# A change to a kernel

A Trainium2 kernel in raw Bass. Each change is traced through the code before it is run; then its result is given, and at the end why.

## The inputs

From the reference program:

~~~python
D_MODEL = 1024
BATCH = 1
SEQ = 128
DEPTH = 2
DEC_BATCH = 1
DEC_SEQ = 128
PAST_LEN = 128
GRID_W = 64
N_EVEN = (DEPTH + 1) // 2
N_ODD = DEPTH // 2
N_MOD = 6
EPS = 1e-6
H_A = 4
DH_A = 64
W_A = H_A * 2 * DH_A
Q_BLOCK = 128
ROPE_BASE = 10000.0
AXIS_FREQS = DH_A // 4
H_B = 4
DK_B = 128
DV_B = 128
W_B = H_B * DV_B
CONV_K = 5
DELTA_CHUNK = 64
IN_EVEN = 3 * W_A + 4 * W_B + 4 * H_B
W_C = D_MODEL
C_GROUPS = 4
C_CHUNK = 128
N_GROUPS = 4
E_PER_GROUP = 8
N_EXPERTS = N_GROUPS * E_PER_GROUP
TOP_K = 2
D_EXPERT = 256
kernel_name = "hybrid_diff_deltanet_gmlp_hmoe_prefix_step"
_drawn_inputs = setup_inputs
def setup_inputs(seed: int = 0) -> dict:
    key = jax.random.key(seed)
    ks = iter(jax.random.split(key, 40))
    nrm = lambda shape, s: jax.random.normal(next(ks), shape, jnp.float32) * s
    gain = lambda shape: 1.0 + nrm(shape, 0.1)
    d = D_MODEL
    return {
        "x_prompt": nrm((BATCH, SEQ, d), 1.0),
        "x_sample": nrm((DEC_BATCH, DEC_SEQ, d), 1.0),
        "cache_k": nrm((DEC_BATCH, N_EVEN, PAST_LEN, H_A, 2 * DH_A), 1.0),
        "cache_v": nrm((DEC_BATCH, N_EVEN, PAST_LEN, H_A, 2 * DH_A), 1.0),
        "state_fwd": nrm((DEC_BATCH, N_EVEN, H_B, DK_B, DV_B), 0.1),
        "state_bwd": nrm((DEC_BATCH, N_EVEN, H_B, DK_B, DV_B), 0.1),
        "c": nrm((DEC_BATCH, d), 1.0),
        "c_ctx": nrm((d,), 1.0),
        "norm_mix": gain((DEPTH, d)),
        "norm_ffn": gain((DEPTH, d)),
        "w_mod": nrm((DEPTH, d, N_MOD * d), d ** -0.5),
        "b_mod": nrm((DEPTH, N_MOD * d), 0.02),
        "w_in_even": nrm((N_EVEN, d, IN_EVEN), d ** -0.5),
        "conv_w": nrm((N_EVEN, CONV_K, 3 * W_B), CONV_K ** -0.5),
        "a_log": jnp.log(jax.random.uniform(next(ks), (N_EVEN, 2, H_B), jnp.float32, 1.0, 16.0)),
        "dt_bias": jnp.log(jnp.expm1(jax.random.uniform(next(ks), (N_EVEN, 2, H_B), jnp.float32, 0.001, 0.1))),
        "delta_norm": gain((N_EVEN, DV_B)),
        "lam_q": nrm((N_EVEN, 2, DH_A), 0.1),
        "lam_k": nrm((N_EVEN, 2, DH_A), 0.1),
        "subln": gain((N_EVEN, 2 * DH_A)),
        "w_out_even": nrm((N_EVEN, W_A + W_B, d), (W_A + W_B) ** -0.5),
        "w_in_odd": nrm((N_ODD, d, 2 * W_C), d ** -0.5),
        "sgu_ln_g": gain((N_ODD, W_C)),
        "sgu_ln_b": nrm((N_ODD, W_C), 0.02),
        "w_spatial": nrm((N_ODD, C_GROUPS, C_CHUNK, C_CHUNK), C_CHUNK ** -0.5),
        "b_spatial": 1.0 + nrm((N_ODD, C_GROUPS, C_CHUNK), 0.1),
        "w_out_odd": nrm((N_ODD, W_C, d), W_C ** -0.5),
        "w_router_group": nrm((DEPTH, d, N_GROUPS), d ** -0.5),
        "b_router_group": nrm((DEPTH, N_GROUPS), 0.01),
        "w_router_expert": nrm((DEPTH, d, N_EXPERTS), d ** -0.5),
        "b_router_expert": nrm((DEPTH, N_EXPERTS), 0.01),
        "w_exp_gate": nrm((DEPTH, N_EXPERTS, d, D_EXPERT), d ** -0.5),
        "w_exp_up": nrm((DEPTH, N_EXPERTS, d, D_EXPERT), d ** -0.5),
        "w_exp_down": nrm((DEPTH, N_EXPERTS, D_EXPERT, d), D_EXPERT ** -0.5),
        "final_norm": gain((d,)),
    }
def setup_inputs(seed=0):
    import zlib
    import numpy as np
    out = dict(_drawn_inputs(seed))
    spreads = {}
    factors = {'b_router_group': 4.215, 'sgu_ln_b': 2.808, 'b_router_expert': 2.669}
    for name, (base, spread) in spreads.items():
        noise = np.random.default_rng([zlib.crc32(name.encode()), seed]).standard_normal(out[name].shape)
        drawn = base * np.exp(spread * noise) if base else spread * noise
        out[name] = jnp.asarray(drawn.astype(out[name].dtype))
    for name, factor in factors.items():
        out[name] = (out[name] * factor).astype(out[name].dtype)
    return out
~~~

## The kernel

This version passes the check below. Parts that the changes do not touch are left out, as marked.

~~~python
import numpy as np
from contextlib import ExitStack
import concourse.bass as bass
from concourse import mybir
F32 = mybir.dt.float32
I32 = mybir.dt.int32
ALU = mybir.AluOpType
ACT = mybir.ActivationFunctionType
AX = mybir.AxisListType
P = 128
D = 1024
KT = D // P
NB = 2
T = NB * P
DEPTH = 2
N_MOD = 6
MT = N_MOD * KT
EPS = 1e-6
H = 4
DH = 64
WA = H * P
LAM_INIT = 0.8 - 0.6
CONV_K = 5
IN_EVEN = 3 * WA + 4 * WA + 4 * H
NG, EG = 4, 8
NE = NG * EG
FE = 256
CAP = 64
PAIRS = NE // 2
LEVELS = 7
RING = 6
SLOT = 4096
BIG = 1e30
OVF = 8
# ... lines 35 to 43 left out
C_EPS = C_J8 + OVF
C_LEV = C_EPS + 2
NC_COLS = C_LEV + 2 * LEVELS * P
V_BMOD = 0
V_NMIX = V_BMOD + DEPTH * MT
# ... lines 49 to 55 left out
def shape_constants():
# ... lines 57 to 72 left out
    pos = np.stack([tok // 64, tok % 64], -1).astype(np.float32)
# ... lines 74 to 84 left out
class Semaphores:
    def __init__(self, sem):
# ... lines 87 to 124 left out
        self.ld_attn = sem("ld_attn")
        self.ld_const = sem("ld_const")
        self.ld_levels = sem("ld_levels")
        self.ld_odd = sem("ld_odd")
        self.ld_router = sem("ld_router")
        self.ld_small = sem("ld_small")
# ... lines 131 to 134 left out
        self.m_gat = sem("m_gat")
        self.m_hid = sem("m_hid")
        self.m_p = sem("m_p")
        self.m_sg = sem("m_sg")
        self.m_td = sem("m_td")
        self.m_turn = sem("m_turn")
        self.m_xg0 = sem("m_xg0")
        self.m_xg1 = sem("m_xg1")
        self.m_yr0 = sem("m_yr0")
        self.m_yr1 = sem("m_yr1")
# ... lines 145 to 161 left out
        self.t_mod = sem("t_mod")
# ... lines 163 to 179 left out
        self.used = sem("used")
        self.v_a = sem("v_a")
# ... lines 182 to 205 left out
        self.v_mod = sem("v_mod")
# ... lines 207 to 215 left out
        self.v_xn = sem("v_xn")
        self.v_xt = sem("v_xt")
        self.v_y = sem("v_y")
class FurtherSemaphores:
    def __init__(self, sem, l):
# ... lines 221 to 223 left out
        self.f_pe = sem(f"f_pe{l}")
        self.f_vpre = sem(f"f_vpre{l}")
        self.f_w = sem(f"f_w{l}")
def build(nc, I, O):
    ctx = ExitStack()
    with ctx:
        def sem(name):
            return ctx.enter_context(nc.semaphore(name))
        S = Semaphores(sem)
        FS = [FurtherSemaphores(sem, l) for l in range(DEPTH)]
        full = [ctx.enter_context(nc.semaphore(f"slot_full{i}")) for i in range(RING)]
        def sb(name, shape, dt=F32):
            return ctx.enter_context(nc.sbuf_tensor(name, shape, dt))
        ring = sb("ring", [P, RING, SLOT])
        xT = sb("xT", [P, KT, NB, P])
        hT = sb("hT", [P, KT, NB, P])
        const = sb("const", [P, NC_COLS])
        cols = sb("cols", [P, NV])
        condT = sb("condT", [P, NB, KT])
        modT = sb("modT", [P, DEPTH * MT, NB])
        mulA = sb("mulA", [P, 2 * DEPTH, KT, NB])
        rstd = sb("rstd", [P, T])
        wab = sb("wab", [P, KT, 4 * H])
        wrt = sb("wrt", [P, DEPTH, KT, NG + NE])
        brt = sb("brt", [P, DEPTH, NG + NE])
        mrow = wrt[:, :, :, :].rearrange("p l k n -> p (l k n)")[:, 0:512]
        small = sb("small", [P, 512])
        route_i = sb("route_i", [1, DEPTH, 16], I32)
# ... lines 252 to 273 left out
        def bcast_mid(v, n):
            return v.unsqueeze(1).to_broadcast([P, n, v.shape[1]])
        def bcast_last(v, n):
            return v.unsqueeze(2).to_broadcast([P, v.shape[1], n])
        bank = [psum[:, b, :] for b in range(8)]
        def heads(v):
            return v.rearrange("p (h n) -> p h n", h=H)
# ... lines 281 to 293 left out
        ckv = part(E0 + 10848, (2, WA))
# ... lines 295 to 317 left out
        xg = part(2048, (KT, 2 * CAP))
        hid = part(3072, (FE,))
        sg = part(3328, (FE,))
        turned = part(3584, (4, P))
        hidT = turned[:, 0:2, :]
        pgT = turned[:, 2:4, :].rearrange("p a n -> p (a n)")
        yr = part(4608, (KT, P))
        Pm = part(5888, (NB, 2 * CAP))
# ... lines 326 to 334 left out
        pos = part(R0 + 392, (NB, NE + 2))
        gat = part(R0 + 460, (NB, NE + 2))
# ... lines 337 to 355 left out
        alog = small[:, 96:104]
        dtb = small[:, 104:112]
# ... lines 358 to 364 left out
        lamq = small[:, 192:320]
        lamk = small[:, 320:448]
# ... lines 367 to 385 left out
        moe_at = [len(stream)]
# ... lines 387 to 395 left out
        wi0 = I["w_in_even"][0].rearrange("(k p) n -> p k n", p=P)
# ... lines 397 to 402 left out
        def chunk_full(eng, name):
            c = index[name]
            eng.wait_ge(full[c % RING], 32 * (c // RING + 1))
# ... lines 406 to 408 left out
        def _(sp):
            def load(c, slot, halves):
                if c is not None and c >= RING:
                    sp.wait_ge(S.used, c - RING + 1)
                for dst, src in halves:
                    sp.dma_start(dst, src).then_inc(full[slot], 16)
            def moe_layer(l):
                wg = I["w_exp_gate"][l].rearrange("(i e) (p k) f -> i e p (k f)", e=4, k=KT)
                wu = I["w_exp_up"][l].rearrange("(i e) (p k) f -> i e p (k f)", e=4, k=KT)
                wd = I["w_exp_down"][l].rearrange("(i e) (a p) n -> i e p a n", e=4, a=2)
                with sp.Fori(0, PAIRS // 2) as i:
                    for u in range(2):
                        for e in range(2):
                            c = moe_at[l] + 3 * u + e
                            sp.wait_ge(S.used, i * 6 + (c - RING + 1))
                            s = c % RING
                            sp.dma_start(ring[:, s, 0:2048], wg[i, 2 * u + e]).then_inc(full[s], 16)
                            sp.dma_start(ring[:, s, 2048:4096], wu[i, 2 * u + e]).then_inc(full[s], 16)
                        c = moe_at[l] + 3 * u + 2
                        sp.wait_ge(S.used, i * 6 + (c - RING + 1))
                        s = c % RING
                        for e in range(2):
                            dst = ring[:, s, 2048 * e:2048 * e + 2048].rearrange("p (a n) -> p a n", a=2)
                            sp.dma_start(dst, wd[i, 2 * u + e]).then_inc(full[s], 16)
            def moe_further(l):
                f = FS[l]
                wg = I["w_exp_gate"][l].rearrange("e (p k) f -> e p (k f)", k=KT)
                wu = I["w_exp_up"][l].rearrange("e (p k) f -> e p (k f)", k=KT)
                wd = I["w_exp_down"][l].rearrange("e (a p) n -> e p a n", a=2)
                end = moe_at[l] + 3 * PAIRS
                sp.wait_ge(S.v_route, l + 1)
# ... lines 440 to 453 stand in the diff
                    sp.nop()
            sp.dma_start(const[:, 0:C_LEV], I["consts"][:, 0:C_LEV]).then_inc(S.ld_const, 16)
            sp.dma_start(vec1[0:DEPTH * MT, :], I["b_mod"].rearrange("l (m p) -> (l m) p", p=P)).then_inc(S.ld_vec, 16)
            sp.dma_start(vec1[96:112, :], I["norm_mix"].rearrange("l (m p) -> (l m) p", p=P)).then_inc(S.ld_vec, 16)
            sp.dma_start(vec1[112:120, :], I["c_ctx"].rearrange("(m p) -> m p", p=P)).then_inc(S.ld_vec, 16)
            sp.dma_start(vec1[120:128, :], I["c"][0].rearrange("(m p) -> m p", p=P)).then_inc(S.ld_vec, 16)
            c = 0
            while c < len(stream):
                kind = stream[c][0]
                if kind == "moe":
                    moe_layer(stream[c][1])
                    moe_further(stream[c][1])
                    c += 3 * PAIRS
                    continue
                s = c % RING
# ... lines 469 to 474 left out
                dst = slot_kn(s)
# ... lines 476 to 478 left out
            for half in range(2):
                for t in range(NB):
                    sp.wait_ge([S.v_fin, S.a_fin][t], half + 1)
                    sp.dma_start(y[t][:, half * 512:half * 512 + 512], yrow[:, t, half * 512:half * 512 + 512]).then_inc(S.stored, 16)
            sp.wait_ge(S.stored, 16 * 8)
        @block.tensor
        def _(pe):
            mm = nc.tensor.matmul
            def used(ins):
                ins.then_inc(S.used, 1)
# ... lines 489 to 491 left out
            nc.tensor.transpose(bank[0][:, P:P + 86], vec2[0:86, :], const[0:86, C_ID:C_ID + 86]).then_inc(S.t_vec, 1)
# ... lines 493 to 499 left out
            def mod_chunk(l, j):
                s = chunk_full(pe, ("mod", l, j))
                w = slot_kn(s)
                g, at = l * MODC // 4 + j // 4, j % 4 * P
                if g > 0 and at == 0:
                    pe.wait_ge(S.a_mrow, g)
                for k in range(KT):
                    for m in range(4):
                        last = mm(bank[7][32 * m:32 * m + NB, at:at + P], condT[:, :, k], w[:, k, m * P:(m + 1) * P],
                                  start=(k == 0), stop=(k == KT - 1))
                used(last)
            def mod_turn(g):
                pe.wait_ge(S.a_mrow, g + 1)
                if g > 0:
                    pe.wait_ge(S.v_mod, g)
                for j in range(4):
                    last = nc.tensor.transpose(bank[6][:, j * P:(j + 1) * P], mrow[:, j * P:(j + 1) * P], ident)
                last.then_inc(S.t_mod, 1)
# ... lines 518 to 526 stand in the diff
                        if k == 0:
                            pe.wait_ge(S.a_sq, 1)
                    elif k % 2 == 0:
# ... lines 530 to 535 left out
                        pe.wait_ge(S.a_sq, SQ0[n] + 2 * t + k // 4 + 1)
                    last = mm(bank[b][:, t * P:(t + 1) * P], ones, sq[:, k, t * P:(t + 1) * P], start=(k == 0), stop=(k == KT - 1))
                last.then_inc(S.t_ms, 1)
# ... lines 539 to 545 stand in the diff
                for t in range(NB):
                    for k in range(KT):
                        if n == 0 and t == 0 and k % 4 == 0:
                            h_ready(1, k // 4)
                        last = mm(bank[2 * n + t], hT[:, k, t, :], w[:, k, :], start=(k == 0), stop=(k == KT - 1))
                    if t == 0:
                        last.then_inc(S.t_qkv, 1)
                used(last)
            for u in range(8):
# ... lines 555 to 562 left out
                for c2 in range(2):
                    m = (u % 2) * 2 + c2
                    for k in range(KT):
                        last = mm(bank[b][:, c2 * T:(c2 + 1) * T], w[:, k, m * P:(m + 1) * P], hT[:, k, :, :],
# ... lines 567 to 571 left out
            pe.wait_ge(S.ld_small, 16 * 5)
# ... lines 573 to 579 left out
            for n in range(5):
# ... lines 581 to 583 left out
                if n == 4:
                    pe.wait_ge(S.ld_attn, 32)
# ... lines 586 to 651 left out
            pe.wait_ge(S.v_mod, 5)
# ... lines 653 to 743 left out
            pe.wait_ge(S.v_mod, 6)
# ... lines 745 to 785 left out
            def moe(l):
                n = 2 * l + 2
                pe.wait_ge(S.ld_router, 16 * 6)
# ... lines 789 to 814 left out
            def experts_up(s0, s1, sem, n):
                for k in range(KT):
                    for e in range(2):
                        w = ring[:, (s0, s1)[e], :].rearrange("p (a k f) -> p k a f", a=2, k=KT)[:, k, :, :]
                        last = mm(bank[0][e * CAP:(e + 1) * CAP, :], xg[:, k, e * CAP:(e + 1) * CAP], w,
                                  start=(k == 0), stop=(k == KT - 1))
                last.then_inc(sem, n)
# ... lines 822 to 827 left out
            def experts_down(half, s):
                for a in range(2):
                    for e in range(2):
                        base = e * 2048 + a * D + half * 512
                        last = mm(bank[1 + half][e * CAP:(e + 1) * CAP, :], hidT[:, a, e * CAP:(e + 1) * CAP],
                                  ring[:, s, base:base + 512], start=(a == 0), stop=(a == 1))
                return last
# ... lines 835 to 839 left out
            def moe_experts(l):
                n0 = l * PAIRS
                q0 = l * (PAIRS + 1)
                pe.wait_ge(S.a_hr, 2 * l + 2)
                pe.wait_ge(S.v_hr, 2 * l + 2)
                for b in range(4):
                    mm(bank[4 + b], zeros[:, 512:640], zeros[:, 0:512], start=True, stop=True, skip_group_check=True)
                pe.wait_ge(S.v_pos, l + 1)
                pe.wait_ge(S.m_p, 2 * q0 + 1)
                gather(0, 3, S.m_gat)
                gather(1, 0, S.m_gat)
                with pe.Fori(0, PAIRS // 2) as i:
                    for u in range(2):
                        c = moe_at[l] + 3 * u
                        s0, s1, s2 = c % RING, (c + 1) % RING, (c + 2) % RING
                        n = n0 + u
                        q = q0 + u
                        pe.wait_ge(S.m_xg0, i * 2 + (q + 1))
                        pe.wait_ge(S.m_xg1, i * 2 + (q + 1))
                        pe.wait_ge(full[s0], i * 32 + 32 * (c // RING + 1))
                        pe.wait_ge(full[s1], i * 32 + 32 * ((c + 1) // RING + 1))
                        experts_up(s0, s1, S.used, 2)
                        pe.wait_ge(S.m_yr0, i * 2 + (q + 1))
                        pe.wait_ge(S.m_yr1, i * 2 + (q + 1))
                        scatter()
                        pe.wait_ge(S.m_hid, i * 2 + (n + 1))
                        pe.wait_ge(S.m_p, i * 4 + (2 * q + 2))
                        turn(S.m_turn)
                        pe.wait_ge(S.m_p, i * 4 + (2 * q + 3))
                        gather(0, 3, S.m_gat)
                        pe.wait_ge(S.m_td, i * 2 + (n + 1))
                        gather(1, 0, S.m_gat)
                        pe.wait_ge(full[s2], i * 32 + 32 * ((c + 2) // RING + 1))
                        experts_down(0, s2).then_inc(S.m_dn, 1)
                        used(experts_down(1, s2))
                pe.wait_ge(S.m_yr0, (l + 1) * (PAIRS + 1))
                pe.wait_ge(S.m_yr1, (l + 1) * (PAIRS + 1))
# ... lines 877 to 888 stand in the diff
                        gather(1, 0, f.f_pe)
# ... lines 890 to 901 stand in the diff
                with pe.Else():
                    pe.nop()
                mm(bank[0][:, 0:16], zeros[:, 512:640], zeros[:, 0:16], start=True, stop=True).then_inc(S.t_fin, 1)
            moe(0)
            moe_experts(0)
            moe_further(0)
            mean_square(3, sqo, 1)
            for j in range(2):
                s = chunk_full(pe, ("in1", 2 + j))
                w = slot_kn(s)
                for t in range(NB):
                    for k in range(KT):
                        if j == 0 and t == 0 and k % 4 == 0:
                            h_ready(3, k // 4)
                        last = mm(bank[4 + 2 * j + t], hT[:, k, t, :], w[:, k, :], start=(k == 0), stop=(k == KT - 1))
                    if t == 0:
                        last.then_inc(S.t_v, 1)
                used(last)
# ... lines 920 to 946 left out
            moe_experts(1)
            moe_further(1)
            mean_square(5, sqf, 1)
            for half in range(2):
                pe.wait_ge(S.v_last, half + 1)
                for t in range(NB):
                    for k in range(4):
                        last = nc.tensor.transpose(bank[2 + 2 * t + half][:, k * P:(k + 1) * P], hT[:, half * 4 + k, t, :], ident)
                    last.then_inc(S.t_last, 1)
        @block.scalar
        def _(act):
            A = nc.scalar.activation
            act.dma_start(vec2[0:16, :], I["norm_ffn"].rearrange("l (m p) -> (l m) p", p=P)).then_inc(S.ld_vec, 16)
            act.dma_start(vec2[16:24, :], I["final_norm"].rearrange("(m p) -> m p", p=P)).then_inc(S.ld_vec, 16)
            act.dma_start(vec2[24:84, :], I["conv_w"][0].rearrange("j (m p) -> (j m) p", p=P)).then_inc(S.ld_vec, 16)
            act.dma_start(vec2[84:85, :], I["delta_norm"]).then_inc(S.ld_vec, 16)
# ... lines 963 to 978 stand in the diff
                act.wait_ge(S.a_chain, count[0])
                A(dst, dst, ACT.Exp, scale=-0.5).then_inc(ev, 1)
            count = [0]
            def squares(n, sq, k0, k1, t0, t1):
                A(sq[:, k0:k1, t0 * P:t1 * P], xT[:, k0:k1, t0:t1, :].rearrange("p k t n -> p k (t n)"), ACT.Square).then_inc(S.a_sq, 1)
            def modulate(n, l, shift, k0, k1, t):
                for k in range(k0, k1):
                    last = A(hT[:, k, t, :], hT[:, k, t, :], ACT.Identity, scale=mulA[:, n - 1, k, t:t + 1],
                             bias=modT[:, l * MT + shift + k, t:t + 1])
                last.then_inc(S.a_h, 1)
            def root_mean(n, b, t0, t1):
# ... lines 990 to 996 stand in the diff
            def mod_row(g):
                act.wait_ge(S.used, index[("mod", g // 3, 4 * (g % 3) + 3)] + 1)
                if g > 0:
                    act.wait_ge(S.t_mod, g)
                A(mrow, bank[7], ACT.Copy).then_inc(S.a_mrow, 1)
            act.wait_ge(S.v_cols, 1)
            A(condT[:, :, :].rearrange("p t k -> p (t k)"), cols[:, V_COND:V_COND + NB * KT], ACT.Silu).then_inc(S.a_silu_c, 1)
# ... lines 1004 to 1013 stand in the diff
                A(qkvt[:, 1, n * WA:(n + 1) * WA], bank[2 * n + 1], ACT.Copy).then_inc(S.a_qkv, 1)
            act.wait_ge(S.g_set, 2)
            for u in (1, 3, 5):
                act.wait_ge(S.used, index[("in0", 3 + u // 2)] + 1)
                A(raw[:, 2 * u:2 * u + 2, :, 2:P + 2].rearrange("p c t n -> p (c t) n"),
                  bank[u].rearrange("p (c n) -> p c n", n=P), ACT.Copy).then_inc(S.a_cv, 1)
            for u in (6, 7):
                if u == 6:
                    act.wait_ge(S.t_cv, 4)
                else:
                    act.wait_ge(S.used, index[("in0", 6)] + 1)
# ... lines 1025 to 1033 left out
            A(alog, alog, ACT.Exp).then_inc(S.a_e1, 1)
# ... lines 1035 to 1096 left out
            for l in range(DEPTH):
                act.dma_start(wrt[:, l, :, 0:NG], I["w_router_group"][l].rearrange("(k p) n -> p k n", p=P)).then_inc(S.ld_router, 16)
                act.dma_start(wrt[:, l, :, NG:], I["w_router_expert"][l].rearrange("(k p) n -> p k n", p=P)).then_inc(S.ld_router, 16)
# ... lines 1100 to 1105 left out
            for g in range(2):
# ... lines 1107 to 1110 left out
                act.dma_start(out[0, 0].rearrange("h k v -> k h v"), heads(g_Lt[g])).then_inc(S.stored, 16)
# ... lines 1112 to 1117 left out
            def moe(l):
                n = 2 * l + 2
                for t in range(NB):
# ... lines 1121 to 1124 left out
                    act.wait_ge(S.v_xn, 2 * (n - 1) + t + 1)
                    modulate(n, l, 3 * KT, 4, KT, t)
                if l == 0:
                    act.dma_start(wsp[:, :, :], I["w_spatial"][0].rearrange("g p q -> p g q")).then_inc(S.ld_odd, 16)
                    act.dma_start(bsp, I["b_spatial"][0].partition_broadcast(P)).then_inc(S.ld_odd, 16)
                    act.dma_start(lng, I["sgu_ln_g"][0].partition_broadcast(P)).then_inc(S.ld_odd, 16)
                    act.dma_start(lnb, I["sgu_ln_b"][0].partition_broadcast(P)).then_inc(S.ld_odd, 16)
# ... lines 1132 to 1142 left out
            def moe_experts(l):
                n0, q0 = l * PAIRS, l * (PAIRS + 1)
                act.wait_ge(S.g_set, 2)
                A(yr[:, 0:4, :], bcast_mid(ones, 4), ACT.Copy, scale=0.0).then_inc(S.m_yr0, 1)
                act.wait_ge(S.m_gat, 2 * q0 + 2)
                A(xg[:, 4:8, :], heads(bank[0]), ACT.Copy).then_inc(S.m_xg1, 1)
                with act.Fori(0, PAIRS // 2) as i:
                    for u in range(2):
                        n, q = n0 + u, q0 + u
                        c = moe_at[l] + 3 * u
                        act.wait_ge(S.used, i * 6 + (c + 2))
                        A(sg, bank[0][:, 0:FE], ACT.Silu).then_inc(S.m_sg, 1)
                        act.wait_ge(S.m_turn, i * 2 + (n + 1))
                        A(turned, heads(bank[0]), ACT.Copy).then_inc(S.m_td, 1)
                        act.wait_ge(S.m_gat, i * 4 + (2 * q + 4))
                        A(xg[:, 4:8, :], heads(bank[0]), ACT.Copy).then_inc(S.m_xg1, 1)
                        act.wait_ge(S.m_dn, i * 2 + (n + 1))
                        A(yr[:, 0:4, :], heads(bank[1]), ACT.Copy).then_inc(S.m_yr0, 1)
            def moe_further(l):
                f = FS[l]
                act.wait_ge(S.v_route, l + 1)
                n = act.value_load(route_i[0:1, l, 0:1], min_val=0, max_val=OVF // 2)
                with act.If(n > 0):
                    with act.Fori(0, n) as i:
                        act.wait_ge(f.f_pe, i * 6 + 3)
                        A(xg[:, 4:8, :], heads(bank[0]), ACT.Copy).then_inc(f.f_act, 1)
                        act.wait_ge(f.f_pe, i * 6 + 4)
                        A(sg, bank[0][:, 0:FE], ACT.Silu).then_inc(f.f_act, 1)
                        act.wait_ge(f.f_pe, i * 6 + 5)
                        A(turned, heads(bank[0]), ACT.Copy).then_inc(f.f_act, 1)
                        act.wait_ge(f.f_pe, i * 6 + 6)
                        A(yr[:, 0:4, :], heads(bank[1]), ACT.Copy).then_inc(f.f_act, 1)
                with act.Else():
                    act.nop()
# ... lines 1177 to 1194 left out
            for n in range(4):
# ... lines 1196 to 1198 left out
                else:
                    act.wait_ge(S.used, index[("in1", 2 + j)] + 1)
                A(vtk[:, t, j * 512:(j + 1) * 512], bank[4 + n], ACT.Gelu_apprx_tanh).then_inc(S.a_gv, 1)
            for b in range(4):
                if b % 2 == 0:
                    act.wait_ge(S.t_u, b // 2 + 1)
                else:
                    act.wait_ge(S.used, index[("in1", b // 2)] + 1)
# ... lines 1207 to 1220 left out
        def _(pool):
# ... lines 1222 to 1224 left out
            pool.wait_ge(S.ld_levels, 16)
            for lev in range(1, LEVELS):
                for g in range(4):
# ... lines 1228 to 1231 left out
                    nc.gpsimd.tensor_tensor(heads(g_B[g]), heads(g_Lt[g]), bcast_mid(level(g % 2, lev), H), ALU.mult).then_inc(S.g_bm, 1)
# ... lines 1233 to 1237 left out
        def _(dve):
# ... lines 1239 to 1246 left out
            for b in (0, 1):
                dve.wait_ge(S.t_x, b + 1)
                V.tensor_copy(xT[:, b * 4:b * 4 + 4, 0, :], heads(bank[1 + b])).then_inc(S.v_xt, 1)
            dve.wait_ge(S.v_cols, 1)
            def modulation(g):
                dve.wait_ge(S.t_mod, g + 1)
                a = g * 16
                V.tensor_tensor(modT[:, a:a + 16, :].rearrange("p (j m) t -> p j m t", m=4),
                                bank[6].rearrange("p (j m x) -> p j m x", j=4, m=4)[:, :, :, 0:NB],
                                cols[:, V_BMOD + a:V_BMOD + a + 16].rearrange("p (j m) -> p j m", m=4).unsqueeze(3).to_broadcast([P, 4, 4, NB]),
                                ALU.add).then_inc(S.v_mod, 1)
# ... lines 1258 to 1266 stand in the diff
                                           modT[:, l * MT + shift + k, t:t + 1], ALU.mult, ALU.add)
# ... lines 1268 to 1281 stand in the diff
                V.tensor_copy(qkvt[:, 0, n * WA:(n + 1) * WA], bank[2 * n]).then_inc(S.v_qkv, 1)
            dve.wait_ge(S.g_set, 2)
            for u in (0, 2, 4):
# ... lines 1285 to 1289 left out
            link(V.tensor_tensor(rtmp.rearrange("p (a n) -> p a n", n=DH), qk.rearrange("p (a n) -> p a n", n=DH),
                                 bcast_mid(const[:, C_COS:C_COS + DH], 16), ALU.mult))
            sinv = const[:, C_SIN:C_SIN + DH].rearrange("p (x s f) -> p x s f", x=2, s=2)
# ... lines 1293 to 1301 left out
            for j in range(CONV_K):
                for ch in range(12):
# ... lines 1304 to 1307 left out
                    else:
                        dve.wait_ge(S.v_conv, 12 * (j - 1) + ch + 1)
                        ins = V.scalar_tensor_tensor(convT[:, ch, :, :], src, tap, convT[:, ch, :, :], ALU.mult, ALU.add)
# ... lines 1311 to 1314 left out
            dve.wait_ge(S.ld_small, 16 * 5)
# ... lines 1316 to 1323 left out
            V.tensor_reduce(lame, lamq.rearrange("p (a n) -> p a n", a=2), AX.X, ALU.add).then_inc(S.v_abx, 1)
# ... lines 1325 to 1348 left out
            for t in range(NB):
                dve.wait_ge(S.a_ors, t + 1)
                V.scalar_tensor_tensor(hT[:, 0:H, t, :], heads(bank[1 + 3 * t]), subl, heads(ors[t]), ALU.mult, ALU.mult).then_inc(S.v_mixed, 1)
            modulation(3)
            dve.wait_ge(S.ld_levels, 16)
# ... lines 1354 to 1363 left out
            for pair in range(2):
                for g in (2 * pair, 2 * pair + 1):
# ... lines 1366 to 1375 left out
                    V.tensor_tensor(heads(g_D[g]), heads(g_D[g]), bcast_mid(tri[d], H), ALU.mult).then_inc(S.v_dd, 1)
                for g in (2 * pair, 2 * pair + 1):
# ... lines 1378 to 1385 left out
                    V.tensor_tensor(heads(g_DT[g]), bcast_mid(ident, H), heads(g_DT[g]), ALU.subtract).then_inc(S.v_dt0, 1)
# ... lines 1387 to 1403 left out
            dve.wait_ge(S.v_mod, 6)
# ... lines 1405 to 1409 left out
            for g in range(4):
                t = g // 2
                if t == 0:
                    V.tensor_tensor(heads(g_X[g]), heads(vtok[:, 0, :]), bcast_last(beta[:, g * H:(g + 1) * H], P), ALU.mult).then_inc(S.v_r, 1)
                else:
# ... lines 1415 to 1417 left out
                    V.tensor_tensor(heads(g_X[g]), heads(g_X[g]), bcast_last(beta[:, g * H:(g + 1) * H], P), ALU.mult).then_inc(S.v_r, 1)
            dve.wait_ge(S.a_kd, 1)
            for g in range(2):
                V.tensor_tensor(heads(g_D[g]), heads(ktok), bcast_last(ekd[:, g * H:(g + 1) * H], P), ALU.mult).then_inc(S.v_kd, 1)
            for t in range(NB):
                dve.wait_ge(S.a_ors, NB + t + 1)
                link(V.scalar_tensor_tensor(g_X[t], bank[6 + t], cols[:, V_DN:V_DN + 1], g_X[2 + t], ALU.mult, ALU.mult))
                V.tensor_tensor(hT[:, H:2 * H, t, :], heads(g_X[t]), gateT[:, :, t, :], ALU.mult).then_inc(S.v_mixed, 1)
            def residual(name, l, t):
                for half in range(2):
                    if t == 0:
                        dve.wait_ge(S.t_wo, 2 * l + half + 1)
                    else:
                        dve.wait_ge(S.used, index[(name, half)] + 1)
# ... lines 1432 to 1435 left out
            def add_scaled(src, b, at):
                for m in (2 * b, 2 * b + 1):
                    for t in range(NB):
                        o = (m % 2) * T + t * P
                        ins = V.scalar_tensor_tensor(xT[:, m, t, :], src[:, o:o + P], modT[:, at + m, t:t + 1],
                                                     xT[:, m, t, :], ALU.mult, ALU.add)
                return ins
            def moe(l):
                n = 2 * l + 2
                for t in range(NB):
                    residual(["out0", "out1"][l], l, t)
                    dve.wait_ge(S.a_rstd, MS0[n] + t + 1)
                    dve.wait_ge(S.v_a, 4)
                    V.tensor_tensor(hT[:, :, t, :], xT[:, :, t, :], bcast_mid(rstd[:, t * P:(t + 1) * P], KT), ALU.mult).then_inc(S.v_xn, 1)
                    dve.wait_ge(S.v_xn, 2 * (n - 1) + t + 1)
# ... lines 1451 to 1459 left out
                V.tensor_tensor(ge, gl, bcast_last(gm, NG), ALU.subtract).then_inc(S.v_rexp, 1)
# ... lines 1461 to 1500 left out
                link(V.tensor_tensor(gat[:, :, 0:NE], oh1, oh2, ALU.add))
                dve.wait_ge(S.t_pos, l + 1)
                link(V.tensor_tensor(pos[:, :, 0:NE], bank[0][:, 0:64].rearrange("p (t e) -> p t e", t=2), msk, ALU.mult))
# ... lines 1504 to 1510 left out
                for r in range(1, OVF // 2):
                    link(V.scalar_tensor_tensor(ovs[:, 1:2], ovs[:, 0:1], 2.0 * r, ovs[:, 1:2], ALU.is_gt, ALU.add))
                V.tensor_copy(route_i[0:1, l, 0:1], ovs[0:1, 1:2]).then_inc(S.v_route, 1)
            def one_hot(dst, positions):
                return V.tensor_tensor(dst.rearrange("p t (e s) -> p t e s", e=2),
                                       const[:, C_SLOT:C_SLOT + CAP].unsqueeze(1).unsqueeze(1).to_broadcast([P, 2, 2, CAP]),
                                       positions.unsqueeze(3).to_broadcast([P, 2, 2, CAP]), ALU.is_equal)
            def weighted(gates):
                return V.tensor_tensor(PG.rearrange("p t (e s) -> p t e s", e=2), Pm.rearrange("p t (e s) -> p t e s", e=2),
# ... lines 1520 to 1551 stand in the diff
                with dve.If(n > 0):
                    pre = [0]
                    def flink(ins):
# ... lines 1555 to 1563 left out
                    flink(V.tensor_tensor(lej, bcast_mid(upto, OVF), bcast_last(const[:, C_J8:C_J8 + OVF], NE), ALU.is_le))
                    ex, exc, rj, en = ovs[:, 8:16], ovs[:, 16:24], ovs[:, 24:32], ovs[:, 32:40]
                    flink(V.tensor_reduce(ex, lej, AX.X, ALU.add))
                    flink(V.tensor_tensor(tj, lej, bcast_mid(nov, OVF), ALU.mult))
                    flink(V.tensor_reduce(exc, tj, AX.X, ALU.add))
                    flink(V.tensor_tensor(rj, const[:, C_J8:C_J8 + OVF], exc, ALU.subtract))
                    flink(V.tensor_scalar(rj, rj, float(CAP), float(CAP), ALU.mult, ALU.add))
                    flink(V.tensor_scalar(en, ex, -1.0, float(NE), ALU.mult, ALU.add))
                    flink(V.tensor_tensor(lej, bcast_mid(const[:, C_E32:C_E32 + NE], OVF), bcast_last(en, NE), ALU.is_equal))
                    for t in range(NB):
                        flink(V.tensor_tensor(tj, lej, bcast_mid(pos[:, t, 0:NE], OVF), ALU.mult))
                        flink(V.tensor_reduce(pos2[:, t, :], tj, AX.X, ALU.add))
                        flink(V.tensor_tensor(tj, lej, bcast_mid(gat[:, t, 0:NE], OVF), ALU.mult))
                        flink(V.tensor_reduce(gat2[:, t, :], tj, AX.X, ALU.add))
# ... lines 1578 to 1584 stand in the diff
                        dve.wait_ge(f.f_dve, i * 5 + 1)
                        weighted(gat2[:, :, bass.ds(i * 2, 2)]).then_inc(f.f_dve, 1)
                        dve.wait_ge(f.f_pe, i * 6 + 2)
                        V.tensor_copy(xg[:, 0:4, :], heads(bank[3])).then_inc(f.f_dve, 1)
                        dve.wait_ge(f.f_act, i * 4 + 2)
                        hidden(f.f_dve)
                        dve.wait_ge(f.f_pe, i * 6 + 6)
                        V.tensor_copy(yr[:, 4:8, :], heads(bank[2])).then_inc(f.f_dve, 1)
                with dve.Else():
                    dve.nop()
# ... lines 1595 to 1598 left out
            moe_experts(0)
            moe_further(0)
# ... lines 1601 to 1637 left out
def kernel(**inputs):
# ... lines 1639 to 1643 left out
    ins = {n[3:]: nc.dram_tensor(n, a.shape, mybir.dt.from_np(a.dtype), kind="ExternalInput").ap() for n, a in arrays.items()}
# ... lines 1645 to 1648 left out
~~~

## The check

Each version is built for the chip and then run in the instruction-level simulator with its race detector on. The run must end, and the outputs must be finite and agree with the reference within bounds. A version can fail by a data race, a semaphore race, a deadlock, NaN or inf, wrong values, a read of memory that it has not written, or a refusal by the build. The simulator fills memory that was never written with NaN and refuses most reads of bytes that still belong to an earlier tile.

## Change 1, to the kernel above

~~~diff
--- before.py
+++ after.py
@@ -440,14 +440,15 @@
                 n = sp.value_load(route_i[0:1, l, 0:1], min_val=0, max_val=OVF // 2)
                 with sp.If(n > 0):
                     sp.wait_ge(f.f_idx, 1)
-                    sp.wait_ge(S.used, end)
+                    sp.wait_ge(S.used, end - RING + 3)
+                    sp.sem_inc(f.f_pe, 1)
                     with sp.Fori(0, n) as i:
                         sp.wait_ge(f.f_pe, i * 6 + 1)
                         for e in range(2):
                             x = sp.value_load(route_i[0:1, l, bass.ds(i * 2 + (1 + e), 1)], min_val=0, max_val=NE - 1)
-                            sp.dma_start(ring[:, e, 0:2048], wg[x]).then_inc(f.f_w, 16)
-                            sp.dma_start(ring[:, e, 2048:4096], wu[x]).then_inc(f.f_w, 16)
-                            dst = ring[:, 2, 2048 * e:2048 * e + 2048].rearrange("p (a n) -> p a n", a=2)
+                            sp.dma_start(ring[:, (end + e) % RING, 0:2048], wg[x]).then_inc(f.f_w, 16)
+                            sp.dma_start(ring[:, (end + e) % RING, 2048:4096], wu[x]).then_inc(f.f_w, 16)
+                            dst = ring[:, (end + 2) % RING, 2048 * e:2048 * e + 2048].rearrange("p (a n) -> p a n", a=2)
                             sp.dma_start(dst, wd[x]).then_inc(f.f_w, 16)
                     sp.wait_ge(S.t_fin, l + 1)
                 with sp.Else():
@@ -518,9 +519,6 @@
             pe.wait_ge(S.g_set, 1)
             mm(bank[7], zeros[:, 512:640], zeros[:, 0:512], start=True, stop=True)
             pe.wait_ge(S.a_silu_c, 1)
-            for j in range(4):
-                mod_chunk(0, j)
-            mod_turn(0)
             def mean_square(n, sq, b):
                 for k in range(KT):
                     if n == 1:
@@ -539,7 +537,12 @@
             def h_ready(n, i):
                 pe.wait_ge(S.v_h, 2 * (n - 1) + i + 1)
                 pe.wait_ge(S.a_h, 2 * (n - 1) + i + 1)
+            mod_chunk(0, 0)
+            mod_chunk(0, 1)
             mean_square(1, sqx, 5)
+            mod_chunk(0, 2)
+            mod_chunk(0, 3)
+            mod_turn(0)
             for n in range(3):
                 s = chunk_full(pe, ("in0", n))
                 w = slot_kn(s)
@@ -877,12 +880,12 @@
                 scatter()
             def moe_further(l):
                 f = FS[l]
+                end = moe_at[l] + 3 * PAIRS
                 pe.wait_ge(S.v_route, l + 1)
                 pe.wait_ge(S.m_xg0, (l + 1) * (PAIRS + 1))
                 pe.wait_ge(S.m_xg1, (l + 1) * (PAIRS + 1))
                 n = pe.value_load(route_i[0:1, l, 0:1], min_val=0, max_val=OVF // 2)
                 with pe.If(n > 0):
-                    pe.sem_inc(f.f_pe, 1)
                     with pe.Fori(0, n) as i:
                         pe.wait_ge(f.f_dve, i * 5 + 1)
                         gather(0, 3, f.f_pe)
@@ -890,12 +893,12 @@
                         pe.wait_ge(f.f_dve, i * 5 + 3)
                         pe.wait_ge(f.f_act, i * 4 + 1)
                         pe.wait_ge(f.f_w, i * 96 + 96)
-                        experts_up(0, 1, f.f_pe, 1)
+                        experts_up(end % RING, (end + 1) % RING, f.f_pe, 1)
                         pe.wait_ge(f.f_dve, i * 5 + 4)
                         turn(f.f_pe)
                         pe.wait_ge(f.f_act, i * 4 + 3)
-                        experts_down(0, 2)
-                        experts_down(1, 2).then_inc(f.f_pe, 1)
+                        experts_down(0, (end + 2) % RING)
+                        experts_down(1, (end + 2) % RING).then_inc(f.f_pe, 1)
                         pe.wait_ge(f.f_act, i * 4 + 4)
                         pe.wait_ge(f.f_dve, i * 5 + 5)
                         scatter().then_inc(f.f_pe, 1)
@@ -963,16 +966,6 @@
             act.dma_start(vec2[85:86, :], I["subln"]).then_inc(S.ld_vec, 16)
             act.dma_start(xin[:, 0, :], I["x_prompt"][0]).then_inc(S.ld_x, 16)
             act.dma_start(xin[:, 1, :], I["x_sample"][0]).then_inc(S.ld_x, 16)
-            act.dma_start(const[:, C_LEV:NC_COLS], I["consts"][:, C_LEV:NC_COLS]).then_inc(S.ld_levels, 16)
-            act.dma_start(wab[:, :, :], wi0[:, :, 7 * 512:IN_EVEN]).then_inc(S.ld_small, 16)
-            act.dma_start(alog, I["a_log"][0].rearrange("a b -> (a b)").partition_broadcast(P)).then_inc(S.ld_small, 16)
-            act.dma_start(dtb, I["dt_bias"][0].rearrange("a b -> (a b)").partition_broadcast(P)).then_inc(S.ld_small, 16)
-            act.dma_start(lamq, I["lam_q"][0].rearrange("a b -> (a b)").partition_broadcast(P)).then_inc(S.ld_small, 16)
-            act.dma_start(lamk, I["lam_k"][0].rearrange("a b -> (a b)").partition_broadcast(P)).then_inc(S.ld_small, 16)
-            act.dma_start(ckv[:, 0, :], I["cache_k"][0, 0].rearrange("t h e -> t (h e)")).then_inc(S.ld_attn, 16)
-            act.dma_start(ckv[:, 1, :], I["cache_v"][0, 0].rearrange("t h e -> t (h e)")).then_inc(S.ld_attn, 16)
-            act.dma_start(brt[:, :, 0:NG], I["b_router_group"].partition_broadcast(P)).then_inc(S.ld_router, 16)
-            act.dma_start(brt[:, :, NG:], I["b_router_expert"].partition_broadcast(P)).then_inc(S.ld_router, 16)
             def inv_root(dst, src, scale, ev, n):
                 A(dst, src, ACT.Ln, bias=epsc, scale=scale).then_inc(S.a_chain, 1)
                 count[0] += 1
@@ -990,7 +983,10 @@
                 act.wait_ge(S.t_ms, MS0[n] + (t0 if n in (2, 4) else 0) + 1)
                 inv_root(rstd[:, t0 * P:t1 * P], bank[b][:, t0 * P:t1 * P], 1.0 / D, S.a_rstd, 0)
             def norm(n, b, l, shift):
-                root_mean(n, b, 0, NB)
+                if n == 3:
+                    root_mean(n, b, 0, NB)
+                else:
+                    act.wait_ge(S.v_a, 1)
                 for half in range(2):
                     act.wait_ge(S.v_xn, 2 * (n - 1) + half + 1)
                     modulate(n, l, shift, 4 * half, 4 * half + 4, 1)
@@ -1004,10 +1000,21 @@
             for b in (2, 3):
                 act.wait_ge(S.t_x, b + 1)
                 A(xT[:, (b % 2) * 4:(b % 2) * 4 + 4, 1, :], heads(bank[1 + b]), ACT.Copy).then_inc(S.a_xt, 1)
-            mod_row(0)
             act.wait_ge(S.a_xt, 2)
             act.wait_ge(S.v_xt, 2)
             squares(1, sqx, 0, KT, 0, NB)
+            root_mean(1, 5, 0, NB)
+            mod_row(0)
+            act.dma_start(const[:, C_LEV:NC_COLS], I["consts"][:, C_LEV:NC_COLS]).then_inc(S.ld_levels, 16)
+            act.dma_start(wab[:, :, :], wi0[:, :, 7 * 512:IN_EVEN]).then_inc(S.ld_small, 16)
+            act.dma_start(alog, I["a_log"][0].rearrange("a b -> (a b)").partition_broadcast(P)).then_inc(S.ld_small, 16)
+            act.dma_start(dtb, I["dt_bias"][0].rearrange("a b -> (a b)").partition_broadcast(P)).then_inc(S.ld_small, 16)
+            act.dma_start(lamq, I["lam_q"][0].rearrange("a b -> (a b)").partition_broadcast(P)).then_inc(S.ld_small, 16)
+            act.dma_start(lamk, I["lam_k"][0].rearrange("a b -> (a b)").partition_broadcast(P)).then_inc(S.ld_small, 16)
+            act.dma_start(ckv[:, 0, :], I["cache_k"][0, 0].rearrange("t h e -> t (h e)")).then_inc(S.ld_attn, 16)
+            act.dma_start(ckv[:, 1, :], I["cache_v"][0, 0].rearrange("t h e -> t (h e)")).then_inc(S.ld_attn, 16)
+            act.dma_start(brt[:, :, 0:NG], I["b_router_group"].partition_broadcast(P)).then_inc(S.ld_router, 16)
+            act.dma_start(brt[:, :, NG:], I["b_router_expert"].partition_broadcast(P)).then_inc(S.ld_router, 16)
             norm(1, 5, 0, 0)
             for n in range(3):
                 act.wait_ge(S.used, index[("in0", n)] + 1)
@@ -1258,9 +1265,6 @@
             def gain(n, l, at, norm_col):
                 V.scalar_tensor_tensor(mulA[:, n, :, :], modT[:, l * MT + at:l * MT + at + KT, :], 1.0,
                                        bcast_last(cols[:, norm_col:norm_col + KT], NB), ALU.add, ALU.mult).then_inc(S.v_a, 1)
-            modulation(0)
-            dve.wait_ge(S.v_mod, 1)
-            gain(0, 0, KT, V_NMIX)
             def modulate(n, l, shift, k0, k1, t):
                 for k in range(k0, k1):
                     last = V.tensor_scalar(hT[:, k, t, :], hT[:, k, t, :], mulA[:, n - 1, k, t:t + 1],
@@ -1268,14 +1272,23 @@
                 last.then_inc(S.v_h, 1)
             def norm(n, l, shift):
                 dve.wait_ge(S.a_rstd, MS0[n] + 1)
+                if n == 1:
+                    for half in range(2):
+                        normalise(4 * half)
+                    modulation(0)
+                    dve.wait_ge(S.v_mod, 1)
+                    gain(0, 0, KT, V_NMIX)
                 dve.wait_ge(S.v_a, 1 if n == 1 else 4)
                 for half in range(2):
                     k = 4 * half
-                    V.tensor_tensor(hT[:, k:k + 4, :, :].rearrange("p k t n -> p k (t n)"),
-                                    xT[:, k:k + 4, :, :].rearrange("p k t n -> p k (t n)"),
-                                    bcast_mid(rstd[:, :], 4), ALU.mult).then_inc(S.v_xn, 1)
+                    if n == 3:
+                        normalise(k)
                     dve.wait_ge(S.v_xn, 2 * (n - 1) + half + 1)
                     modulate(n, l, shift, k, k + 4, 0)
+            def normalise(k):
+                V.tensor_tensor(hT[:, k:k + 4, :, :].rearrange("p k t n -> p k (t n)"),
+                                xT[:, k:k + 4, :, :].rearrange("p k t n -> p k (t n)"),
+                                bcast_mid(rstd[:, :], 4), ALU.mult).then_inc(S.v_xn, 1)
             norm(1, 0, 0)
             for n in range(3):
                 dve.wait_ge(S.t_qkv, n + 1)
@@ -1520,32 +1533,7 @@
                                        gates.unsqueeze(3).to_broadcast([P, 2, 2, CAP]), ALU.mult)
             def hidden(ev):
                 V.tensor_tensor(hid, bank[0][:, FE:2 * FE], sg, ALU.mult).then_inc(ev, 1)
-            def moe_experts(l):
-                n0, q0 = l * PAIRS, l * (PAIRS + 1)
-                one_hot(Pm, pos[:, :, 0:2]).then_inc(S.m_p, 1)
-                dve.wait_ge(S.m_p, 2 * q0 + 1)
-                weighted(gat[:, :, 0:2]).then_inc(S.m_p, 1)
-                V.memset(turned, 0.0)
-                V.memset(yr[:, 4:8, :], 0.0).then_inc(S.m_yr1, 1)
-                dve.wait_ge(S.m_gat, 2 * q0 + 1)
-                V.tensor_copy(xg[:, 0:4, :], heads(bank[3])).then_inc(S.m_xg0, 1)
-                with dve.Fori(0, PAIRS // 2) as i:
-                    for u in range(2):
-                        n, q = n0 + u, q0 + u
-                        c = moe_at[l] + 3 * u
-                        dve.wait_ge(S.m_gat, i * 4 + (2 * q + 2))
-                        dve.wait_ge(S.m_p, i * 4 + (2 * q + 2))
-                        one_hot(Pm, pos[:, :, bass.ds(i * 4 + (2 * u + 2), 2)]).then_inc(S.m_p, 1)
-                        dve.wait_ge(S.m_sg, i * 2 + (n + 1))
-                        hidden(S.m_hid)
-                        dve.wait_ge(S.m_turn, i * 2 + (n + 1))
-                        dve.wait_ge(S.m_p, i * 4 + (2 * q + 3))
-                        weighted(gat[:, :, bass.ds(i * 4 + (2 * u + 2), 2)]).then_inc(S.m_p, 1)
-                        dve.wait_ge(S.m_gat, i * 4 + (2 * q + 3))
-                        V.tensor_copy(xg[:, 0:4, :], heads(bank[3])).then_inc(S.m_xg0, 1)
-                        dve.wait_ge(S.used, i * 6 + (c + 3))
-                        V.tensor_copy(yr[:, 4:8, :], heads(bank[2])).then_inc(S.m_yr1, 1)
-            def moe_further(l):
+            def further_tables(l):
                 f = FS[l]
                 dve.wait_ge(S.v_route, l + 1)
                 n = dve.value_load(route_i[0:1, l, 0:1], min_val=0, max_val=OVF // 2)
@@ -1578,7 +1566,40 @@
                     flink(V.tensor_tensor(pos2, pos2, bcast_mid(rj, 2), ALU.subtract))
                     flink(V.tensor_scalar(ex, ex, float(NE - 1), None, ALU.min))
                     V.tensor_copy(route_i[0:1, l, 1:1 + OVF], ex[0:1, :]).then_inc(f.f_idx, 1)
+                with dve.Else():
+                    dve.nop()
+            def moe_experts(l):
+                n0, q0 = l * PAIRS, l * (PAIRS + 1)
+                one_hot(Pm, pos[:, :, 0:2]).then_inc(S.m_p, 1)
+                dve.wait_ge(S.m_p, 2 * q0 + 1)
+                weighted(gat[:, :, 0:2]).then_inc(S.m_p, 1)
+                V.memset(turned, 0.0)
+                V.memset(yr[:, 4:8, :], 0.0).then_inc(S.m_yr1, 1)
+                dve.wait_ge(S.m_gat, 2 * q0 + 1)
+                V.tensor_copy(xg[:, 0:4, :], heads(bank[3])).then_inc(S.m_xg0, 1)
+                further_tables(l)
+                with dve.Fori(0, PAIRS // 2) as i:
+                    for u in range(2):
+                        n, q = n0 + u, q0 + u
+                        c = moe_at[l] + 3 * u
+                        dve.wait_ge(S.m_gat, i * 4 + (2 * q + 2))
+                        dve.wait_ge(S.m_p, i * 4 + (2 * q + 2))
+                        one_hot(Pm, pos[:, :, bass.ds(i * 4 + (2 * u + 2), 2)]).then_inc(S.m_p, 1)
+                        dve.wait_ge(S.m_sg, i * 2 + (n + 1))
+                        hidden(S.m_hid)
+                        dve.wait_ge(S.m_turn, i * 2 + (n + 1))
+                        dve.wait_ge(S.m_p, i * 4 + (2 * q + 3))
+                        weighted(gat[:, :, bass.ds(i * 4 + (2 * u + 2), 2)]).then_inc(S.m_p, 1)
+                        dve.wait_ge(S.m_gat, i * 4 + (2 * q + 3))
+                        V.tensor_copy(xg[:, 0:4, :], heads(bank[3])).then_inc(S.m_xg0, 1)
+                        dve.wait_ge(S.used, i * 6 + (c + 3))
+                        V.tensor_copy(yr[:, 4:8, :], heads(bank[2])).then_inc(S.m_yr1, 1)
+            def moe_further(l):
+                f = FS[l]
+                n = dve.value_load(route_i[0:1, l, 0:1], min_val=0, max_val=OVF // 2)
+                with dve.If(n > 0):
                     dve.wait_ge(S.m_gat, 2 * (l + 1) * (PAIRS + 1))
+                    dve.wait_ge(S.m_p, 2 * (l + 1) * (PAIRS + 1))
                     with dve.Fori(0, n) as i:
                         dve.wait_ge(f.f_pe, i * 6 + 1)
                         one_hot(Pm, pos2[:, :, bass.ds(i * 2, 2)]).then_inc(f.f_dve, 1)
~~~

### Trace

1. Hunks in order.
 - SP `moe_further`: waits on `S.used` for `end - RING + 3`, increments `f.f_pe`, and targets slots `(end + e) % RING` and `(end + 2) % RING`.
 - PE: the four `mod_chunk(0, j)` and `mod_turn(0)` move after `h_ready`, with `mean_square(1, sqx, 5)` between chunks 1 and 2 (banks 5, 6, 7).
 - PE `moe_further`: loses its `sem_inc` and takes the new slots.
 - ACT: ten DMA issues move after `mod_row(0)`; `squares` and `root_mean(1, 5, 0, NB)` now precede `mod_row(0)`; `norm` waits on `S.v_a` when n is not 3.
 - DVE: `modulation(0)` and `gain` move into `norm`, after two `normalise` calls (`S.v_xn`, `hT`).
 - DVE: the overflow tables become `further_tables`, called before the expert loop; `moe_further` gains an `S.m_p` wait.

2. Ring slots. Are slots `end..end+2` free at the new wait? `PAIRS` is 16, so a layer has 48 chunks. These slots last held chunks end-6, end-5 and end-4, the u=0 pair of the last trip. `experts_up(s0, s1, S.used, 2)` brings used to end-4 and `used(experts_down(1, s2))` to end-3, which equals `end - RING + 3`. Every PE read of the three slots precedes that value; the skill's tensor-engine page says matmuls complete in program order. Chunks end-3..end-1 sit in the other three slots, which PE may still be reading, and they are not touched.

3. The reader side. PE uses `end % RING`, `(end + 1) % RING` and `(end + 2) % RING`, the same numbers, with `end = moe_at[l] + 3 * PAIRS` defined locally. Its `f.f_w` wait is i*96+96, and six DMAs of 16 per trip make 96. Trip 1's DMAs wait for f_pe 7. After the loop, `sp.wait_ge(S.t_fin, l + 1)` holds the next stream loads until PE has finished.

4. `f_pe` now has two incrementers. Can a wait be met by the wrong one? SP gives 1. PE gives gather 2, gather 3, up 4, turn 5, down 6, scatter 7. PE's first waits on `f.f_dve, i * 5 + 1`, which DVE supplies only after `dve.wait_ge(f.f_pe, i * 6 + 1)`. So value 1 can come only from SP, and every PE increment is ordered after it through DVE. ACT's waits 3, 4, 5, 6 are then reached only by PE. With n up to 4, the last trip starts at 19 on the same chain. SP's own trip-0 wait is met by its own earlier increment.

5. SP's token can arrive while the main expert loop still runs. What did PE's old token guard? PE had then waited for `m_xg0` and `m_xg1`, so gathers were done and copied out.
 - DVE is in order and past its loop, and `dve.wait_ge(S.m_gat, 2 * (l + 1) * (PAIRS + 1))` needs 34 for layer 0: 2 before the loop plus 16 pairs of 2. That orders the new `Pm` after every gather that reads it.
 - `PG` was last turned before the loop's final `m_turn` wait.
 - `m_p` reaches 2 + 32 = 34, so the added wait is met.
 - PE itself still waits for `m_xg0` and `m_xg1` at 17 before gathering into banks 3 and 0 again.
 - The final `yr` reads precede the further gathers in PE order, and `yr` is rewritten only at f_pe 6.

6. The moved tables. They use `pos`, `gat`, `nov`, `ovs` and `route_i`; the routing code finishes these on DVE, and `dve.wait_ge(S.v_route, l + 1)` remains. The loop reads `pos` and `gat` but does not write them. The `flink` chain still orders `pos2` and `gat2`. `f_idx` is incremented earlier, which cannot hold SP back. The second `value_load` follows the first's `v_route` wait on the same engine, and the later write covers `route_i[..., 1:9]`, not column 0.

7. Could the table scratch overlap `xg`, `yr`, `sg`, `hid` or `PG`? The definitions of `lej`, `tj`, `pos2`, `gat2` are left out. In the old order the tables ran before the `m_gat` wait, while PE could still read `Pm` and `turned` and ACT could still write `xg[:, 4:8]` and `yr[:, 0:4]`, so overlap with those would have raced already. Overlap with `sg`, `hid` or `PG` is not excluded by a printed line. This is residual risk, not a finding.

8. Front of the kernel, for a cycle. ACT gives `a_silu_c`, copies `xT`, waits `a_xt` 2 and `v_xt` 2, and squares. PE runs chunks 0 and 1 (needing only `a_silu_c` and DMA), then `mean_square` on `a_sq` 1. ACT's `root_mean` takes `t_ms`. PE runs chunks 2 and 3; `mod_row(0)` waits for used 4, copies bank 7 and gives `a_mrow` 1; `mod_turn(0)` fills bank 6; DVE's `modulation(0)` takes `t_mod` 1. Nothing upstream waits for a later item. The stream order mod 0..3 then in0 matches the chunk uses.

9. Banks. While ACT reads bank 5, PE writes bank 7. PE writes bank 5 again at in0 n=2, after `h_ready(1, ...)`, whose `v_h` follows `a_rstd`. Bank 6 is read by `modulation(0)` before any `v_h`, so its next writer is also behind it.

10. `norm` on DVE. `normalise` is defined before `norm(1, 0, 0)` runs. It reads `xT` after `a_rstd`, which follows ACT's `a_xt` and `v_xt` waits. `v_xn` becomes 1 and 2, as `half + 1` expects. Then come the `v_mod` 1 wait, `gain`, and the `v_a` 1 wait before `modulate`. For n=3, normalisation stays inside the half loop behind `v_a` 4, so counts are unchanged.

11. Does ACT still see `mulA` and `modT`? `v_xn` no longer follows `gain`, but `act.wait_ge(S.v_a, 1)` replaces that order, and DVE waited for `v_mod` 1 before `gain`. For n=3, ACT's `v_xn` wait still follows DVE's `v_a` 4.

12. `squares` lost `mod_row`'s used-4 wait. What could `sqx` overwrite? The `xin` transposes are covered by `t_x` 4 and `v_xt`, and the vector transposes by `v_cols`. `inv_root` uses `epsc`; `t_ms` comes from PE, which already read `const`. The `a_chain` count is unaffected, as `mod_row` adds none.

13. Late DMAs. Their totals do not change: `ld_small` 80, `ld_attn` 32, `ld_router` 96, `ld_levels` 16. The printed consumers wait for those totals. They used to run concurrently with `squares`, so a new overlap is not introduced. Their issue depends only on step 8's chain.

14. Forecast: no fault follows from the printed lines. The riskiest new access is SP's early write into slots `end..end+2`, closed by `sp.wait_ge(S.used, end - RING + 3)`. The remaining doubt is the unseen table scratch of step 7. The version is expected to pass.

Verdict before the run: it passes the check (chance of passing: 83 in 100).

### Result

The version passed the check.

## Why change 1 passed

A near version failed with a data race:

~~~text
RaceCondition: Single-core race (core 0)
READ(modT) without proper synchronization with prior op WRITE(modT) which is DVE instruction #6, but this READ is only synchronized with DVE instructions through #4.
Prior Instruction I-3950 : DVE TensorTensor wait:S[t_mod]>=1 out=[dt.float32@modT_set:[[192, 128], [1, 32]]] in=[dt.float32@psum_set+3072:[[4096, 128], [32, 16], [1, 2]], dt.float32@cols_set:[[214, 128], [1, 16], [0, 2]]] op=AluOpType.add  update:S[v_mod]++1
[cut]
~~~

From that version to this one:

~~~diff
--- before.py
+++ after.py
@@ -986,4 +986,6 @@
                 if n == 3:
                     root_mean(n, b, 0, NB)
+                else:
+                    act.wait_ge(S.v_a, 1)
                 for half in range(2):
                     act.wait_ge(S.v_xn, 2 * (n - 1) + half + 1)
@@ -1598,4 +1600,5 @@
                 with dve.If(n > 0):
                     dve.wait_ge(S.m_gat, 2 * (l + 1) * (PAIRS + 1))
+                    dve.wait_ge(S.m_p, 2 * (l + 1) * (PAIRS + 1))
                     with dve.Fori(0, n) as i:
                         dve.wait_ge(f.f_pe, i * 6 + 1)
~~~

The weakest place is ACT's shift and scale of the first norm. Before the change DVE ran `modulation(0)` and `gain(0, 0, KT, V_NMIX)`, then waited on `S.v_a`, before the multiply that raises `S.v_xn`, so ACT's `v_xn` wait also covered `modT` and `mulA`. Now both `normalise` calls come first, and `v_xn` 1 or 2 no longer orders either write.

The new `act.wait_ge(S.v_a, 1)` restores it: in the printed lines only `gain` raises `v_a`, and `gain` follows DVE's `dve.wait_ge(S.v_mod, 1)`. The one wait therefore covers `modT` and `mulA` together.

The near version lacked that wait. Its message blames a READ of `modT` against the TensorTensor that updates `v_mod`, DVE #6, while the reader is ordered only through #4. The two `normalise` calls run directly before #6, so #4 is likely the first of them, which `v_xn` 1 covers. The reader is not named; it is likely ACT's `bias=modT[...]`, since DVE waits on `v_mod` itself.

The rule, that a reader on another engine needs a wait (or a barrier) that covers the write, as the wait on `gain`'s increment does here, comes from the message and the code.

The other differing line, the `m_p` wait, does not appear in the printed part of the message; no run of a version lacking it alone is shown.

On a chip. No chip run of this version is shown, and a pass in the simulator leaves that open.

The trace in hindsight. The forecast was right, and step 11 decided it: it names the lost order and the `v_a` wait that replaces it.

Step 7 is false in "PE could still read `Pm`": DVE's last loop wait, `i * 6 + (c + 3)` at i=7, u=1, is `end`, which `used(experts_down(1, s2))` reaches only after the last `gather(1, 0, S.m_gat)`.

Step 7 left the table scratch open because its definitions are left out; the passing run shows no fault from it for these inputs, but no printed line shows that they take the `n > 0` branch, in which the tables run. Step 8 took the stream order, and step 12 the placement of `sqx` and the increments of `t_x` and `v_cols`, without printed lines. The other counts hold: `end - 3` used, 96 for `f_w`, 34 for `m_gat` and `m_p`, 19 for the last trip.

To carry over. When a write moves behind a semaphore increment that another engine waits on, list every buffer that the old wait covered and check that the reader has a wait which now follows each of those writes.
